# A change to a kernel

A Trainium2 kernel in Tile. Each change is traced through the code before it is run; then its result is given, and at the end why.

## The inputs

From the reference program:

~~~python
D_MODEL = 1024
BATCH = 1
SEQ = 512
DEPTH = 2
N_MIXERS = 2
N_NSA_LAYERS = (DEPTH + 1) // 2
N_RG_LAYERS = DEPTH // 2
EPS = 1e-6
NSA_HEADS = 16
NSA_GROUPS = 4
NSA_HPG = NSA_HEADS // NSA_GROUPS
HEAD_DIM = 64
CMP_STRIDE = 16
CMP_BLOCK = 2 * CMP_STRIDE
CMP_HIDDEN = 256
SEL_BLOCK = 64
SEL_TOP_N = 8
WINDOW = 512
Q_BLOCK = 128
N_BRANCH = 3
Q_DIM = NSA_HEADS * HEAD_DIM
KV_DIM = NSA_GROUPS * HEAD_DIM
NSA_IN = Q_DIM + 6 * KV_DIM + N_BRANCH * NSA_HEADS
RNN_WIDTH = 1408
RNN_BLOCKS = 16
RNN_BLOCK_W = RNN_WIDTH // RNN_BLOCKS
CONV_WIDTH = 4
RG_C = 8.0
FFN_HIDDEN = ((8 * D_MODEL // 3 + 255) // 256) * 256
kernel_name = "hybrid_nsa_rglru_block"
_drawn_inputs = setup_inputs
def setup_inputs(seed: int = 0) -> dict:
    key = jax.random.key(seed)
    ks = jax.random.split(key, 24)
    nrm = lambda k, shape, s: jax.random.normal(k, shape, jnp.float32) * s
    D, NN, NR = D_MODEL, N_NSA_LAYERS, N_RG_LAYERS
    a0 = jax.random.uniform(ks[20], (NR, RNN_WIDTH), jnp.float32, 0.9, 0.999)
    s0 = a0 ** (1.0 / RG_C)
    return {
        "x": nrm(ks[0], (BATCH, SEQ, D), 1.0),
        "c": nrm(ks[1], (BATCH, D), 1.0),
        "ada_w": nrm(ks[2], (DEPTH, D, 6 * D), 0.5 * D ** -0.5),
        "ada_b": nrm(ks[3], (DEPTH, 6 * D), 0.02),
        "norm1_g": 1.0 + nrm(ks[4], (DEPTH, D), 0.1),
        "norm2_g": 1.0 + nrm(ks[5], (DEPTH, D), 0.1),
        "nsa_w_in": nrm(ks[6], (NN, D, NSA_IN), D ** -0.5),
        "nsa_w_out": nrm(ks[7], (NN, Q_DIM, D), Q_DIM ** -0.5),
        "nsa_cmp_pos": nrm(ks[8], (NN, 2, CMP_BLOCK, HEAD_DIM), 0.1),
        "nsa_cmp_w1": nrm(ks[9], (NN, 2, CMP_BLOCK * HEAD_DIM, CMP_HIDDEN), (CMP_BLOCK * HEAD_DIM) ** -0.5),
        "nsa_cmp_w2": nrm(ks[10], (NN, 2, CMP_HIDDEN, HEAD_DIM), CMP_HIDDEN ** -0.5),
        "nsa_q_gain": 1.0 + nrm(ks[11], (NN, HEAD_DIM), 0.1),
        "nsa_k_gain": 1.0 + nrm(ks[12], (NN, N_BRANCH, HEAD_DIM), 0.1),
        "rg_w_in": nrm(ks[13], (NR, D, 2 * RNN_WIDTH), D ** -0.5),
        "rg_conv_w": nrm(ks[14], (NR, CONV_WIDTH, RNN_WIDTH), CONV_WIDTH ** -0.5),
        "rg_conv_b": nrm(ks[15], (NR, RNN_WIDTH), 0.02),
        "rg_w_a": nrm(ks[16], (NR, RNN_BLOCKS, RNN_BLOCK_W, RNN_BLOCK_W), RNN_BLOCK_W ** -0.5),
        "rg_b_a": nrm(ks[17], (NR, RNN_BLOCKS, RNN_BLOCK_W), 0.02),
        "rg_w_x": nrm(ks[18], (NR, RNN_BLOCKS, RNN_BLOCK_W, RNN_BLOCK_W), RNN_BLOCK_W ** -0.5),
        "rg_b_x": nrm(ks[19], (NR, RNN_BLOCKS, RNN_BLOCK_W), 0.02),
        "rg_lam": jnp.log(s0) - jnp.log1p(-s0),
        "rg_w_out": nrm(ks[21], (NR, RNN_WIDTH, D), RNN_WIDTH ** -0.5),
        "ffn_w_in": nrm(ks[22], (DEPTH, D, 2 * FFN_HIDDEN), D ** -0.5),
        "ffn_w_out": nrm(ks[23], (DEPTH, FFN_HIDDEN, D), FFN_HIDDEN ** -0.5),
    }
def setup_inputs(seed=0):
    import zlib
    import numpy as np
    out = dict(_drawn_inputs(seed))
    spreads = {}
    factors = {'nsa_cmp_pos': 5.393,
     'nsa_q_gain': 8.0,
     'nsa_k_gain': 8.0,
     'rg_conv_b': 2.905,
     'rg_b_a': 58.665,
     'rg_b_x': 23.326}
    for name, (base, spread) in spreads.items():
        noise = np.random.default_rng([zlib.crc32(name.encode()), seed]).standard_normal(out[name].shape)
        drawn = base * np.exp(spread * noise) if base else spread * noise
        out[name] = __import__('jax').numpy.asarray(drawn.astype(out[name].dtype))
    for name, factor in factors.items():
        out[name] = (out[name] * factor).astype(out[name].dtype)
    return out
~~~

## The kernel

This version passes the check below. Parts that the changes do not touch are left out, as marked.

~~~python
import numpy as np
from contextlib import ExitStack, contextmanager
from functools import partial
import concourse.bass as bass
import concourse.tile as tile
from concourse import mybir
F32 = mybir.dt.float32
F32R = mybir.dt.float32r
BF16 = mybir.dt.bfloat16
AF = mybir.ActivationFunctionType
OP = mybir.AluOpType
AX = mybir.AxisListType.X
PSUM = bass.MemoryType.PSUM
D = 1024
S = 512
KT = D // 128
NT = S // 128
ALL = slice(0, S)
HALVES = (slice(0, S // 2), slice(S // 2, S))
EPS = 1e-6
TINY = float(np.finfo(np.float32).tiny)
NEG = -1e30
GROUPS = 4
HPG = 4
HD = 64
NCMP = S // 16 - 1
RW = 1408
RT = RW // 128
BW = 88
FH = 2816
HT = FH // 128
def rg_order():
    order, edge = [], []
    for j in range(RT):
        ch = list(range(128 * j, 128 * j + 128))
        p, q = -(128 * j) % BW, (128 * j + 128) % BW
        edge.append((p, q))
        if j % 2 == 0:
            left, full, right = ch[:p], ch[p:128 - q], ch[128 - q:]
            ch = right + full[:64 - q] + left + full[64 - q:]
        order += ch
    return np.array(order), edge
RG_ORDER, RG_EDGE = rg_order()
def gate_sources(j):
    if j % 2:
        ends = [(j - 1, 0, RG_EDGE[j - 1][1]), (j + 1, 64, RG_EDGE[j + 1][0])]
        (k, r0, n), short = sorted(ends, key=lambda e: -e[2])
        return [[(j, 0, 128)], [(k, r0, -(-n // 32) * 32), short]]
    return [[(k, 0, 128)] for k in (j - 1, j, j + 1) if 0 <= k < RT]
VEC = {}
def _vec_layout():
    o = 0
    for name, n in (("ada_b", 96), ("n1", 16), ("n2", 16), ("cw", 44), ("cb", 11),
                    ("ba", 11), ("bx", 11), ("lam", 11), ("qg", 1), ("kg", 3), ("pos", 32)):
        VEC[name] = o
        o += n
    return o
NVEC = _vec_layout()
def step(name):
    def wrap(f):
        def run(self, *a, **k):
            with self.pri(name):
                return f(self, *a, **k)
        return run
    return wrap
class Split:
    def __init__(self, parts):
        self.parts = parts
    def __getitem__(self, s):
        for c, hi, lo in self.parts:
            if c.start <= s.start and s.stop <= c.stop:
                t = slice(s.start - c.start, s.stop - c.start)
                return hi[:, t], lo[:, t]
        raise IndexError(s)
class Build:
    def __init__(self, ctx, tc, ins, out):
        self.ctx, self.tc, self.nc = ctx, tc, tc.nc
        self.ins, self.out = ins, out
        pool = lambda name, **k: ctx.enter_context(tc.tile_pool(name=name, bufs=1, **k))
        self.const = pool("const")
        self.big = pool("big")
        self.wp = pool("wp")
        self.wk = pool("wk")
        self.ps = pool("ps", space=PSUM)
        self.rot = 0
    hold = None
    PRIORITY = {
        "ada1": -140, "ada2": -20, "ck": -60, "cmp": -60, "comb": 90, "exp": -170, "fill": -6, "first2": -40,
        "first4": -20, "gates": -60, "gproj": -25, "krms": -20, "kt": 60, "late": 30, "lo": -300, "max": 20,
        "mod1": -100, "mod2": 40, "mod3": -66, "nsc1": -41, "nsc2": -40, "pres3": -20, "psplit": 10, "pv": 15,
        "q": -9, "qk": -33, "qr": 20, "res": 140, "scale": 60, "scan": -300, "turn": -8, "up": -100, "ws2": -20
    }
    phase = 0
    @contextmanager
    def pri(self, name):
        off = self.PRIORITY.get(f"{name}{self.phase}", self.PRIORITY.get(name, 0))
        self.tc.cur_priority -= off
        yield
        self.tc.cur_priority += off
    SLOTS = {"A": 24, "B": 28, "K": 8, "T": 9}
    KW = 1056
    def slot(self, tag, dt=F32, name=None, w=512):
        t = self.big.tile([128, self.KW if tag == "K" else 512], dt, name=name or f"slot{tag}", tag=tag,
                          bufs=self.SLOTS[tag])
        return t[:, :w]
    def pair(self, dt=F32, name=None):
        t = self.slot("K", dt, name, 1024)
        return t[:, :512], t[:, 512:]
    BANKS = {"mm": 1, "sc": 3, "tr": 3, "pv": 1}
    ROT = ["mm", "sc", "tr", "sc", "tr", "sc", "tr", "pv"]
    TAGS = ["tr", "tr", "tr", "pv", "mm", "sc", "sc", "sc"]
    def bank(self, tag=None):
        if tag is None:
            tag = self.ROT[self.rot % 8]
            self.rot += 1
        return self.ps.tile([128, 512], F32, name="bank_" + tag, tag=tag, bufs=self.BANKS[tag])
    def setup(self):
        nc, c = self.nc, self.const
        row = self.raw(self.ins["c"], D)[:1]
        self.x, self.early = [], []
        for n in range(KT):
            self.x.append(self.slot("A", name="x"))
            nc.sync.dma_start(self.x[n], self.ins["x"][:, n])
            if n >= KT - 2:
                self.early.append(self.raw(self.ins["ada_w"][0, KT * (n - KT + 2)], D, True))
        self.vec = c.tile([128, NVEC], F32, name="vec")
        nc.sync.dma_start(self.vec, self.ins["vec"])
        self.ones = c.tile([128, 128], F32, name="ones")
        nc.vector.memset(self.ones, 1.0)
        self.cond = c.tile([128, D], F32, name="cond")
        b = [self.bank("sc") for _ in range(2)]
        self.idle_bank = self.bank("mm")
        nc.scalar.activation(self.cond[:, 0:1], self.ones[:, 0:1], AF.Silu)
        self.warm(8, self.ones)
        for h in range(2):
            nc.tensor.matmul(b[h], self.ones[:1], row[:, 512 * h:512 * h + 512], start=True, stop=True)
        for h in range(2):
            nc.scalar.activation(self.cond[:, 512 * h:512 * h + 512], b[h], AF.Silu)
        self.mhalf = c.tile([128, 16], F32, name="mhalf")
        nc.vector.memset(self.mhalf, -0.5)
        self.ident = c.tile([128, 128], F32, name="ident")
        nc.vector.memset(self.ident, 1.0)
        nc.gpsimd.affine_select(self.ident, self.ident, [[-1, 128]], OP.is_equal, 0.0, base=0,
                                channel_multiplier=1)
        self.identb = c.tile([128, 128], BF16, name="identb")
        nc.vector.tensor_copy(self.identb, self.ident)
        z = self.slot("T")
        nc.vector.memset(z, 0.0)
        nc.gpsimd.affine_select(z[:, 0:128], z[:, 0:128], [[-1, 128]], OP.is_ge, NEG, base=0,
                                channel_multiplier=1)
        for i in range(NT):
            s = z[:, 128 + 32 * i:160 + 32 * i]
            nc.gpsimd.affine_select(s, s, [[-16, 32]], OP.is_ge, NEG, base=128 * i - 31,
                                    channel_multiplier=1)
        m = self.mask = c.tile([128, 640], BF16, name="mask")
        nc.vector.memset(m[:, 416:544], 0.0)
        nc.vector.tensor_copy(m[:, 0:160], z[:, 0:160])
        for to in (160, 288):
            nc.vector.tensor_copy(m[:, to:to + 128], z[:, 0:128])
        nc.vector.tensor_copy(m[:, 544:640], z[:, 160:256])
        self.valid = c.tile([128, 1], F32, name="valid")
        nc.gpsimd.affine_select(self.valid, self.ones[:, 0:1], [[-1, 1]], OP.is_ge, 0.0, base=-31,
                                channel_multiplier=1)
        self.mod = {}
    def warm(self, n, src):
        for _ in range(n):
            self.nc.tensor.matmul(self.idle_bank[:, :128], self.ones, src[:, :128], start=True, stop=True)
    def load_x(self, behind):
        self.x = []
        for n in range(KT):
            self.x.append(self.slot("A", name="x"))
            d = self.nc.sync.dma_start(self.x[n], self.ins["x"][:, n])
            self.after(d.ins, behind.ins.name)
    def v(self, name, i, n=1):
        return self.vec[:, VEC[name] + i:VEC[name] + i + n]
    def raw(self, src, w, wide=False):
        t = self.slot("K", name="adaw", w=1024) if wide else self.wp.tile([128, 1024], F32, name="wraw", bufs=4)
        d = self.nc.sync.dma_start(t[:src.shape[0], :w], src)
        if self.hold is not None:
            self.after(d.ins, self.hold.ins.name)
        return t
    def behind(self):
        if self.todo:
            l, m, n = self.todo.pop(0)
            with self.pri("ada"):
                self.ada(l, m, n, self.behind_on)
    def chunk(self, src, w, how="av"):
        r = self.raw(src, w)
        cut = w // 2 if w == 560 else -(-w // 256) * 128
        parts = []
        for c in (slice(0, cut), slice(cut, w)):
            n = c.stop - c.start
            hi = self.wp.tile([128, 512], F32R, name="whi", bufs=6)[:, :n]
            lo = self.wp.tile([128, 512], F32R, name="wlo", bufs=6)[:, :n]
            with self.pri("ws"):
                self.split(r[:, c], hi, lo, how)
            parts.append((c, hi, lo))
        self.behind()
        return Split(parts)
    def split(self, full, hi, lo, how="av"):
        nc = self.nc
        if how[0] == "a":
            nc.scalar.activation(hi, full, AF.Copy)
        elif how[0] == "v":
            nc.vector.tensor_copy(hi, full)
        else:
            nc.gpsimd.tensor_scalar(hi, full, 1.0, 1.0, op0=OP.mult, op1=OP.mult)
        e = nc.vector if how[1] == "v" else nc.gpsimd
        e.tensor_tensor(lo, full, hi.bitcast(F32), op=OP.subtract)
    def mm3(self, out, w, x, first, last, **k):
        mm = partial(self.nc.tensor.matmul, **k)
        a = mm(out, w[0], x[0], start=first, stop=False)
        mm(out, w[0], x[1], start=False, stop=False)
        return a, mm(out, w[1], x[0], start=False, stop=last)
    def ada(self, l, m, n, engine, w=None):
        nc = self.nc
        if (l, m) not in self.mod:
            self.mod[l, m] = self.const.tile([128, KT], F32, name=f"mod{l}{m}")
        mod = self.mod[l, m][:, n:n + 1]
        if w is None:
            w = self.raw(self.ins["ada_w"][l, KT * m + n], D)
        done = engine.scalar_tensor_tensor(w, w, 1.0, self.cond, op0=OP.mult, op1=OP.mult, accum_out=mod)
        engine.tensor_tensor(mod, mod, self.v("ada_b", 48 * l + KT * m + n), op=OP.add)
        return done
    def rsqrt(self, v, n):
        r = self.wk.tile([128, 16], F32, name="rs_r", bufs=4)[:, :n]
        self.nc.gpsimd.tensor_tensor(r, v, self.mhalf[:, :n], op=OP.pow)
        return r
    def sq_add(self, n, engine, cs=ALL, apart=(KT - 1,)):
        nc = self.nc
        t = self.slot("T", name="sq")[:, cs]
        nc.scalar.activation(t, self.x[n][:, cs], AF.Square)
        if n == 0:
            self.sq[cs.start] = [t]
            if cs is ALL:
                self.sq[HALVES[1].start] = [t[:, HALVES[1]]]
        elif n in apart:
            self.sq[cs.start].append(t)
        else:
            s = self.sq[cs.start][-1][:, :cs.stop - cs.start]
            engine.tensor_tensor(s, s, t, op=OP.add)
    @step("nsc")
    def norm_scale(self, cs=ALL, behind=None, warm=None):
        nc = self.nc
        w = cs.stop - cs.start
        nt = w // 128
        R = self.bank()
        p = R[:, w:w + nt] if w < 512 else self.bank()[:, :nt]
        parts = self.sq[cs.start]
        for i, t in enumerate(parts):
            for j in range(nt):
                nc.tensor.matmul(p[:, j:j + 1], t[:, 128 * j:128 * j + 128], self.ones[:, 0:1],
                                 start=i == j == 0, stop=t is parts[-1] and j == nt - 1,
                                 skip_group_check=True)
        v = self.wk.tile([128, NT], F32, name="nv", bufs=2)[:, :nt]
        m = nc.vector.tensor_scalar(v, p, 1.0 / D, EPS, op0=OP.mult, op1=OP.add)
        if behind is not None:
            self.after(m.ins, behind.ins.name)
        r = self.rsqrt(v, nt)
        dg = self.slot("T")[:, :w].rearrange("p (a b) -> p a b", a=nt)
        d = nc.vector.tensor_tensor(dg, self.ident[:, None, :].to_broadcast([128, nt, 128]),
                                    r[:, :, None].to_broadcast([128, nt, 128]), op=OP.mult)
        if warm:
            self.after(d.ins, warm[0].ins.name)
            self.warm(warm[1], parts[-1])
        nc.tensor.matmul(R[:, :w], self.ones, dg.rearrange("p a b -> p (a b)"), start=True, stop=True)
        if warm:
            self.warm(warm[2], dg.rearrange("p a b -> p (a b)"))
        return R[:, :w]
    def hh_tile(self, n, R, A, B, cs=ALL, to=None):
        nc = self.nc
        t = self.slot("T")[:, cs]
        nc.vector.tensor_tensor(t, self.x[n][:, cs], R, op=OP.mult)
        nc.scalar.activation(t, t, AF.Identity, bias=B[:, n:n + 1], scale=A[:, n:n + 1])
        hi, lo = to or (self.slot("A", F32R, "hh"), self.slot("A", F32R, "hh"))
        self.split(t, hi[:, cs], lo[:, cs])
        return hi, lo
    @step("mod")
    def modulate(self, l, which, cs, R=None):
        if cs.start == 0:
            self.hh = [None] * KT
        if R is None:
            R = self.norm_scale(cs)
        A = self.make_A(l, which)
        for n in range(KT):
            self.hh[n] = self.hh_tile(n, R, A, self.mod[l, 0 if which == 1 else 3], cs, self.hh[n])
    @step("first")
    def first(self, src, ts):
        w = [self.chunk(src[t], 1024) for t in ts]
        p = [self.bank() for _ in w]
        for cs in HALVES:
            for k in range(KT):
                x = [t[:, cs] for t in self.hh[k]]
                for i in range(len(w)):
                    self.mm3(p[i][:, cs], w[i][128 * k:128 * k + 128], x, k == 0, k == KT - 1,
                             skip_group_check=True)
        return p
    def make_A(self, l, which, cols=slice(0, 8)):
        A = self.A.get((l, which))
        if A is None:
            A = self.A[l, which] = self.const.tile([128, 8], F32, name=f"A{l}{which}")
        o = VEC["n1" if which == 1 else "n2"] + 8 * l
        m = 1 if which == 1 else 4
        self.nc.vector.scalar_tensor_tensor(A[:, cols], self.mod[l, m][:, cols], 1.0,
                                            self.vec[:, o:o + 8][:, cols], op0=OP.add, op1=OP.mult)
        return A
    def residual(self, n, psum, gate, cs=ALL):
        x = self.x[n][:, cs]
        self.nc.vector.scalar_tensor_tensor(x, psum[:, cs], gate[:, n:n + 1], x, op0=OP.mult, op1=OP.add)
    def ffn(self, l, last):
        nc = self.nc
        self.behind_on = nc.vector
        if l == 0:
            self.todo += [(0, 5, n) for n in range(KT)] + [(1, m, n) for m in (1, 0, 2, 4, 3, 5) for n in range(KT)]
        src = self.ins["ffn_in"][l]
        early = dict(zip((0, HT, 1), self.first(src, (0, HT, 1))))
        if l == 0:
            self.rg_prepare()
        h = []
        for j in range(HT):
            p = []
            for t in (j, HT + j):
                if t not in early:
                    w = self.chunk(src[t], 1024)
                    early[t] = self.bank()
                    for k in range(KT):
                        self.mm3(early[t], w[128 * k:128 * k + 128], self.hh[k], k == 0, k == KT - 1)
                p.append(early[t])
            g = self.slot("T")
            nc.scalar.activation(g, p[0], AF.Silu)
            nc.vector.tensor_tensor(g, g, p[1], op=OP.mult)
            hi, lo = self.pair(F32R, "h") if j >= HT - 8 else (self.slot("B", F32R, "h"), self.slot("B", F32R, "h"))
            self.split(g, hi, lo)
            h.append((hi, lo))
        self.project_out(self.ins["ffn_out"][l], h, self.mod[l, 5], None if last else (1, 1))
    def project_out(self, src, h, gate, then):
        K = len(h)
        step = 1 if K > 16 else 2
        for n0 in list(range(0, KT - step)) + [KT - step]:
            ns = range(n0, n0 + (step if n0 == KT - step else 1))
            b = [self.bank() for _ in ns]
            w = {}
            for cs in HALVES if len(b) == KT - n0 and then is not None else (ALL,):
                for n, p in zip(ns, b):
                    for k in range(K):
                        if (n, k // 8) not in w:
                            k0 = k - k % 8
                            c = slice(128 * k0, 128 * min(k0 + 8, K))
                            w[n, k // 8] = self.chunk(src[n, :, c], c.stop - c.start)
                        o = 128 * (k % 8)
                        self.mm3(p[:, cs], w[n, k // 8][o:o + 128], [t[:, cs] for t in h[k]],
                                 k == 0, k == K - 1, skip_group_check=True)
                    with self.pri("pres"):
                        self.residual(n, p, gate, cs)
                    if then is None:
                        self.nc.sync.dma_start(self.out[n][:, cs], self.x[n][:, cs])
                    else:
                        self.sq_add(n, self.nc.gpsimd, cs)
                if cs is not ALL and then is not None:
                    if cs.start == 0:
                        while self.todo:
                            self.behind()
                    self.modulate(*then, cs)
    def nsa(self):
        nc, tc = self.nc, self.tc
        for n in range(KT):
            self.sq_add(n, nc.vector, apart=range(1, KT))
        first, last = [self.ada(0, m, 0, nc.vector, self.early[m]) for m in (0, 1)]
        R = self.norm_scale(behind=first, warm=(last, 6, 6))
        with tc.tile_pool(name="nsa", bufs=1) as np_:
            self.np_ = np_
            self.V, self.qs, self.oT, self.cells, self.ends = {}, {}, {}, [], []
            self.gates = np_.tile([128, NT, 48], F32, name="gates")
            self.qg = np_.tile([128, 1], F32, name="qg")
            nc.vector.tensor_scalar(self.qg, self.v("qg", 0), HD ** -0.5, None, op0=OP.mult)
            hh = self.hh = []
            cb = [self.bank(t) for t in self.TAGS[:4]]
            wb = [self.bank(t) for t in self.TAGS[4:]]
            for k in range(KT):
                for m in (0, 1) if k else ():
                    self.ada(0, m, k, nc.vector, self.raw(self.ins["ada_w"][0, KT * m + k], D, True))
                A = self.make_A(0, 1, slice(k, k + 1))
                hh.append(self.hh_tile(k, R, A, self.mod[0, 0]))
                w = self.chunk(self.ins["nsa_w1"][k], 1024)
                for t in range(4):
                    s = slice(128 * t, 128 * t + 128)
                    self.mm3(cb[t], w[s], hh[k], k == 0, k == KT - 1)
                for i in range(NT):
                    s = slice(128 * i, 128 * i + 128)
                    self.mm3(wb[i], (hh[k][0][:, s], hh[k][1][:, s]),
                             w[512:1024], k == 0, k == KT - 1)
            self.K = {g: [self.slot("K", F32R, f"K{g}", self.KW) for _ in range(2)] for g in range(GROUPS)}
            self.todo += [(0, m, n) for m in (2, 4, 3) for n in range(KT)]
            self.behind_on = nc.vector
            ct = [self.slot("T", name="ct") for _ in cb]
            for t, b in zip(ct, cb):
                nc.scalar.activation(t, b, AF.Copy)
            wr = self.key_rms([b[:, :256] for b in wb])
            self.values([b[:, 256:] for b in wb], "w")
            s1 = self.sel(1, self.TAGS[:4])
            kn = self.key_norm([b[:, :256] for b in wb], wr)
            self.values([b[:, :256] for b in s1], "s")
            s0 = self.sel(0, self.TAGS[4:])
            self.key_tiles(kn, "w")
            sr = self.key_rms([b[:, :256] for b in s0])
            flat = [self.blocks(0, ct[:2], nc.vector), self.blocks(1, ct[2:], nc.scalar)]
            hid = [self.compress(0, flat[0])]
            kn2 = self.key_norm([b[:, :256] for b in s0], sr)
            hid.append(self.compress(1, flat[1]))
            self.key_tiles(kn2, "s")
            q = [self.queries(0, ("sc", "sc"))]
            ck = self.compressed(0, hid[0])
            self.compressed(1, hid[1])
            for g in range(1, GROUPS - 1):
                q.append(self.queries(g, ("pv", "mm") if g % 2 else ("sc", "sc")))
                if g == 1:
                    self.compressed_keys(ck)
                self.query_tiles(g - 1, q[g - 1])
            self.late = {1: lambda: q.append(self.queries(3, ("pv", "mm"))),
                         0: lambda: self.query_tiles(2, q[2]),
                         3: lambda: self.query_tiles(3, q[3])}
            self.phase = 1
            self.attention()
    def after(self, later, earlier):
        self.tc.add_manual_dep(later, earlier, mybir.DependencyInfo(
            mybir.DependencyClass.NoSync, mybir.DependencyReason.DATA), reason="order")
    @step("krms")
    def key_rms(self, banks):
        nc = self.nc
        ss = self.wk.tile([128, NT, GROUPS], F32, name="kss")
        for i in range(NT):
            t = self.slot("T")
            nc.scalar.activation(t[:, :256], banks[i], AF.Square)
            nc.vector.tensor_reduce(ss[:, i], t[:, :256].rearrange("p (g d) -> p g d", g=GROUPS),
                                    axis=AX, op=OP.add)
        v = self.wk.tile([128, 16], F32, name="kv", bufs=4)[:, :16]
        nc.vector.tensor_scalar(v, ss.rearrange("p a b -> p (a b)"), 1.0 / HD, EPS,
                                op0=OP.mult, op1=OP.add)
        return self.rsqrt(v, 16).rearrange("p (a b) -> p a b", a=NT)
    def key_norm(self, banks, r):
        nc = self.nc
        kn = []
        for i in range(NT):
            t = self.slot("T", name="kn")
            nc.vector.tensor_tensor(
                t.rearrange("p (g e d) -> p g e d", g=GROUPS, e=2),
                banks[i].rearrange("p (g d) -> p g d", g=GROUPS)[:, :, None, :]
                .to_broadcast([128, GROUPS, 2, HD]),
                r[:, i, :, None, None].to_broadcast([128, GROUPS, 2, HD]), op=OP.mult)
            kn.append(t)
        return kn
    def values(self, banks, br):
        nc = self.nc
        for i in range(NT):
            V = self.V[br, i] = self.slot("B", F32R, "V").rearrange("p (g d) -> p g d", g=GROUPS)
            src = banks[i].rearrange("p (g d) -> p g d", g=GROUPS)
            nc.scalar.activation(V[:, :, 0:HD], src, AF.Copy)
            nc.vector.tensor_tensor(V[:, :, HD:], src, V[:, :, 0:HD].bitcast(F32), op=OP.subtract)
    @step("kt")
    def key_tiles(self, kn, br):
        for g in range(GROUPS):
            p = self.bank("tr")
            for i in range(NT):
                col = 3 - i if br == "w" else i
                self.nc.tensor.transpose(p[:, 128 * col:128 * col + 128],
                                         kn[i][:, 128 * g:128 * g + 128], self.ident)
            self.keys(g, slice(0, 512) if br == "w" else slice(544, 1056), p, 2 if br == "w" else 1)
    def keys(self, g, cols, psum, gi):
        nc = self.nc
        gain = self.v("kg", gi)
        hi, lo = (t[:, cols] for t in self.K[g])
        nc.scalar.activation(hi, psum, AF.Copy, scale=gain)
        nc.vector.scalar_tensor_tensor(lo, psum, gain, hi.bitcast(F32), op0=OP.mult, op1=OP.subtract)
    def blocks(self, kv, ct, engine):
        nc = self.nc
# ... lines 476 to 481 left out
        for gt in range(2):
            src = ct[gt].rearrange("p (c r) -> p r c", r=16)
            for gp in range(2):
                ph = slice(64 * gp, 64 * gp + 64)
                for jp in range(2):
                    for q in range(4):
                        r0 = 8 * (q % 2) + jp
                        dst = fs[q][64 * jp:64 * jp + 64, :, 2 * gt + gp, :NCMP]
                        full = src[ph, r0:r0 + 7:2, q // 2:q // 2 + NCMP]
                        if engine is nc.scalar:
                            nc.scalar.activation(dst, full, AF.Copy)
                        else:
# ... lines 494 to 496 left out
    def compress(self, kv, flat):
        nc = self.nc
        b = self.bank("tr")
        for c in range(4):
            w = self.raw(self.ins["cmp_w1"][kv, c], 1024)
            for j in range(4):
                for m in range(2):
                    nc.tensor.matmul(b[:, 128 * m:128 * m + 128],
                                     w[:, 256 * j + 128 * m:256 * j + 128 * m + 128],
                                     flat[c][:, j].rearrange("p g c -> p (g c)"),
                                     start=c == j == m == 0, stop=c == j == 3 and m == 1,
                                     skip_group_check=True)
        bias = self.wk.tile([128, 2], F32, name="cb", bufs=2)
        hid = self.slot("T")[:, :256].rearrange("p (m c) -> p m c", m=2)
# ... lines 511 to 514 left out
    def compressed(self, kv, hid):
# ... lines 516 to 520 left out
        for m in range(2):
            nc.tensor.matmul(o[:, :HD], hid[:, m], self.cw2[:, kv, m], start=m == 0, stop=m == 1)
        t = self.slot("T")
        if kv == 0:
            ss = self.wk.tile([128, 1], F32, name="css", bufs=1)
            nc.scalar.activation(t[:, :HD], o[:, :HD], AF.Square, accum_out=ss)
            v = self.wk.tile([128, 1], F32, name="cv", bufs=1)
# ... lines 528 to 533 left out
        V = V2[0:32]
        for g in range(GROUPS):
            nc.scalar.activation(t[0:32, HD * g:HD * g + HD], o[32 * g:32 * g + 32, :HD], AF.Copy)
        src = t[0:32, :256].rearrange("p (g d) -> p g d", g=GROUPS)
        self.split(src, V[:, :, :HD], V[:, :, HD:])
        nc.scalar.activation(V2[32:64], V.bitcast(F32), AF.Copy)
    @step("ck")
    def compressed_keys(self, kn):
        p = self.bank("tr")
        self.nc.tensor.transpose(p[:, :128], kn, self.ident)
        for g in range(GROUPS):
            self.keys(g, slice(512, 544), p[:, 32 * g:32 * g + 32], 0)
    def sel(self, half, tags):
# ... lines 547 to 556 left out
        for i in range(NT):
            nc.scalar.activation(self.gates[:, i, 24 * half:24 * half + 24], nb[i][:, 256:280], AF.Sigmoid)
        return nb
    @step("q")
    def queries(self, g, tags):
        qb = [self.bank(t) for t in tags]
        for k in range(KT):
            if k % 4 == 0:
                w = self.chunk(self.ins["nsa_wq"][g, k // 4], 1024, "av")
            cs = slice(256 * (k % 4), 256 * (k % 4) + 256)
            for i in range(NT):
                s = slice(128 * i, 128 * i + 128)
                self.mm3(qb[i // 2][:, 256 * (i % 2):256 * (i % 2) + 256],
                         (self.hh[k][0][:, s], self.hh[k][1][:, s]), w[cs], k == 0 and i % 2 == 0,
                         k == KT - 1 and i % 2 == 1, skip_group_check=True)
        return [self.query_rms(b) for b in qb]
    @step("qr")
    def query_rms(self, b):
        nc = self.nc
        ss = self.wk.tile([128, 2, HPG], F32, name="qss", bufs=1)
        t = self.slot("T")
        nc.scalar.activation(t, b, AF.Square)
        nc.vector.tensor_reduce(ss, t.rearrange("p (i h d) -> p i h d", i=2, h=HPG), axis=AX, op=OP.add)
        v = self.wk.tile([128, 16], F32, name="kv", bufs=4)[:, :8]
        nc.vector.tensor_scalar(v, ss.rearrange("p a b -> p (a b)"), 1.0 / HD, EPS,
                                op0=OP.mult, op1=OP.add)
        return b, self.rsqrt(v, 8).rearrange("p (a b) -> p a b", a=2)
    def query_norm(self, b, r):
        t = self.slot("T", name="qn")
        self.nc.vector.tensor_tensor(t.rearrange("p (i h d) -> p i h d", i=2, h=HPG),
                                     b.rearrange("p (i h d) -> p i h d", i=2, h=HPG),
                                     r[:, :, :, None].to_broadcast([128, 2, HPG, HD]), op=OP.mult)
        return t
    def query_tiles(self, g, qn):
        nc = self.nc
        for j, t in enumerate([self.query_norm(*b) for b in qn]):
            p = self.bank("tr")
            for a in range(4):
                nc.tensor.transpose(p[:, 128 * a:128 * a + 128], t[:, 128 * a:128 * a + 128], self.ident)
            for i in range(2):
                q = self.slot("B", F32R, "qs").rearrange("p (h t) -> p h t", h=HPG)
# ... lines 598 to 604 left out
    ORDER = (3, 0, 2, 1)
    ORDER_LAST = (0, 1, 3, 2)
    LEAD = 3
    def items(self):
        for g in range(GROUPS):
            for i in self.ORDER if g < GROUPS - 1 else self.ORDER_LAST:
                parts = [[("c", "s", "w")], [("c", "w"), ("s",)], [("c", "w"), ("s",)], [("c",), ("w",), ("s",)]][i]
                for x, brs in enumerate(parts):
                    yield g, i, brs, x == 0, x == len(parts) - 1
    def attention(self):
# ... lines 615 to 618 left out
        for t, (g, i, brs, first, last) in enumerate(items):
            while ahead < min(t + self.LEAD + 1, len(items)):
                wait = self.room(*items[ahead][1:3])
                if wait is None:
                    break
                P[ahead] = self.softmax(*items[ahead][:3], wait)
                if ahead in self.late:
                    with self.pri("late"):
                        self.late[ahead]()
                ahead += 1
            if first and 2 * g not in self.oT:
                tag = "A" if g == 0 else "B"
                for a in range(2):
# ... lines 632 to 635 left out
            if last:
                with self.pri("comb"):
                    self.combine(g, i, o)
                if i == self.ORDER[-1]:
# ... lines 640 to 645 left out
            if fill and (t % 3 == 0 or g == GROUPS - 1):
                with self.pri("fill"):
                    for _ in fill[0]:
                        break
# ... lines 650 to 654 left out
        while self.todo:
            self.behind()
        R = self.norm_scale(HALVES[0])
        for _ in self.w_out_last(HALVES[1]):
# ... lines 659 to 661 left out
    def combine(self, g, i, o):
# ... lines 663 to 670 left out
        for a in range(2):
            ts = slice(128 * i, 128 * i + 128)
            with self.pri("lo"):
                self.split(ful[:, a], self.oT[2 * g + a][0][:, ts], self.oT[2 * g + a][1][:, ts], "ag")
    def softmax(self, g, i, brs, behind):
        nc, mm = self.nc, self.nc.tensor.matmul
        q = self.qs[g, i]
        L = 128 * (i + 1)
        nb = len(brs)
        nm, sm, r = (self.np_.tile([128, 12], F32, name=x, tag=x, bufs=6)[:, :HPG * nb]
                     .rearrange("p (h b) -> p h b", h=HPG) for x in ("nm", "sm", "rr"))
        P, cell = {}, {}
        pc = self.np_.tile([128, HPG, 32], F32, name="pc", bufs=2) if "c" in brs else None
# ... lines 684 to 699 left out
        for h in range(HPG):
            bank = banks[0][0] if brs == ("c",) and h else self.bank("sc")
            b = bank[:, 32 * h:32 * h + 32] if brs == ("c",) else bank[:, :n]
            one = brs == ("c",)
            with self.pri("qk"):
                m = mm(b, q[:, h], kh[:, ks], start=h == 0 or not one, stop=False, skip_group_check=one)
                if behind:
                    self.after(m.ins, self.ends[behind - 1].ins.name)
                mm(b, q[:, h], kl[:, ks], start=False, stop=False, skip_group_check=one)
                for x, (c, at) in enumerate(masks):
                    mm(b[:, c], self.identb, self.mask[:, at:at + c.stop - c.start], start=False,
                       stop=x == len(masks) - 1)
            banks.append((bank, b))
            if not one:
                self.exps(h, b, cols, brs, P, cell, pc, nm, sm, L)
        if brs == ("c",):
            mm(bank[:, :128], self.identb, self.mask[:, None, 608:640].to_broadcast([128, HPG, 32]),
               start=False, stop=True, skip_group_check=True)
            for h, (_, b) in enumerate(banks):
                self.exps(h, b, cols, brs, P, cell, pc, nm, sm, L)
        gates = self.gates[:, i, 12 * g:12 * g + 12].rearrange("p (h b) -> p h b", h=HPG)
        gates = gates[:, :, {("c",): slice(0, 1), ("s",): slice(1, 2), ("w",): slice(2, 3),
                             ("c", "w"): slice(0, 3, 2), ("c", "s", "w"): slice(0, 3)}[brs]]
        with self.pri("scale"):
            nc.vector.tensor_scalar(sm, sm, TINY, None, op0=OP.max)
            nc.vector.reciprocal(r, sm)
            nc.vector.tensor_tensor(r, r, gates, op=OP.mult)
            for x, br in enumerate(brs):
                if br == "c":
# ... lines 729 to 737 left out
    def exps(self, h, b, cols, brs, P, cell, pc, nm, sm, L):
        nc = self.nc
        for x, br in enumerate(brs):
# ... lines 741 to 747 left out
            P[br, h] = dst
            with self.pri("max"):
                nc.vector.tensor_reduce(nm[:, h, x:x + 1], b[:, cols[br]] if len(brs) > 1 else b, axis=AX,
                                        op=OP.max, negate=True)
            with self.pri("exp"):
                nc.scalar.activation(dst, b[:, cols[br]] if len(brs) > 1 else b, AF.Exp, bias=nm[:, h, x:x + 1],
                                     accum_out=sm[:, h, x:x + 1])
    def room(self, i, brs):
        cells = (len(brs) - ("c" in brs)) * -(-HPG // (512 // (128 * (i + 1))))
        t = len(self.cells) - 1
        cap = 16 if t < 15 else 12
        held = cells
        while t >= 0 and held + self.cells[t] <= cap:
            held += self.cells[t]
            t -= 1
        if t >= len(self.ends):
            return None
        self.cells.append(cells)
        return t + 1
    def weigh(self, g, i, brs, P, o, first, last):
        nc, mm = self.nc, self.nc.tensor.matmul
        units = []
        for br in brs:
# ... lines 771 to 776 left out
        for u, (n, srcs, V) in enumerate(units):
            with self.pri("turn"):
                t = self.bank("tr")
                for h in range(HPG):
                    nc.tensor.transpose(t[:n, 128 * h:128 * h + 128], srcs[h], self.ident)
            ph = self.slot("T", F32R, "ph")
            if n == 32:
                with self.pri("psplit"):
                    self.split(t[:32], ph[:32], ph[32:64])
                with self.pri("pv"):
                    end = mm(o, V[:, g], ph[:64], start=first and u == 0, stop=last and u == len(units) - 1)
                continue
            pl = self.slot("T", F32R, "pl")
            with self.pri("psplit"):
                self.split(t, ph, pl)
            with self.pri("pv"):
                mm(o, V[:, g], ph, start=first and u == 0, stop=False)
                end = mm(o, V[:, g], pl, start=False, stop=last and u == len(units) - 1)
        self.ends.append(end)
    def w_out(self, part):
        k0, kn = ((0, 4), (4, 2))[part]
        per = 8 // kn
        for n0 in range(0, KT, per):
# ... lines 800 to 803 left out
            for n in range(n0, n0 + per):
                b = self.bank("mm")
                for k in range(kn):
                    o = 128 * (kn * (n - n0) + k)
                    self.mm3(b, w[o:o + 128], self.oT[k0 + k], k == 0, k == kn - 1)
                with self.pri("res"):
                    self.residual(n, b, self.mod[0, 2])
    def w_out_last(self, cs):
        if cs.start == 0:
            self.wl = [self.chunk(self.ins["nsa_wo"][6 + c], 1024) for c in range(2)]
        for n in range(KT):
            if n % 2 == 0:
                yield
            b = self.bank("mm" if cs.start == 0 else None)
            for k in range(2):
                o = 128 * (2 * (n % 4) + k)
                self.mm3(b[:, cs], self.wl[n // 4][o:o + 128], [t[:, cs] for t in self.oT[6 + k]], k == 0, k == 1)
            self.residual(n, b, self.mod[0, 2], cs)
            self.sq_add(n, self.nc.gpsimd, cs)
    def rg_prepare(self):
# ... lines 824 to 840 left out
        nc.vector.tensor_tensor(s, s, w, op=OP.mult)
        nc.vector.tensor_scalar(e, lam, -1.0, 0.0, op0=OP.mult, op1=OP.max)
        nc.vector.scalar_tensor_tensor(e, s, 2.0, e, op0=OP.mult, op1=OP.add)
        self.sp_neg = c.tile([128, RT], F32, name="sp_neg")
        self.sp_pos = c.tile([128, RT], F32, name="sp_pos")
        nc.vector.tensor_scalar(self.sp_neg, e, -8.0, None, op0=OP.mult)
        nc.vector.tensor_scalar(self.sp_pos, e, 8.0, None, op0=OP.mult)
    def rg(self):
        nc, tc = self.nc, self.tc
        src = self.ins["rg_in"]
        early = dict(zip((RT, RT + 1, RT + 2), self.first(src, (RT, RT + 1, RT + 2))))
        def project(t):
            if t in early:
                return early[t]
            w = self.chunk(src[t], 1024)
            b = self.bank()
            for k in range(KT):
                s = slice(128 * k, 128 * k + 128)
                self.mm3(b, w[s], self.hh[k], k == 0, k == KT - 1)
            return b
        u, us, r, iu, vv = {}, {}, {}, {}, {}
        def conv(j):
            b = project(RT + j)
            up = self.slot("T")
            with self.pri("up"):
                nc.scalar.activation(up, b, AF.Copy)
            u[j] = self.slot("B", name="u")
# ... lines 868 to 874 left out
        pos = 0
        def gates(j):
            ks = gate_sources(j)
            n = len(ks)
            o = sum(len(gate_sources(i)) for i in range(j)) * 256
            w = self.chunk(self.ins["rg_g"][:, o:o + 256 * n], 256 * n)
            xs = []
            for src in ks:
                if len(src) == 1:
                    xs.append((128, us[src[0][0]]))
                    continue
                edge = self.pair(F32R, "edge")
                at = 0
                for k, r0, rn in src:
                    for to, full in zip(edge, us[k]):
                        nc.gpsimd.tensor_scalar(to[at:at + rn], full[r0:r0 + rn].bitcast(F32), 1.0, 1.0,
# ... lines 891 to 911 left out
        for j in range(RT):
            conv(j)
            while done < RT and (j == RT - 1 or min(done + 1, RT - 1) < j):
                with self.pri("gates"):
                    end = gates(done)
                done += 1
        with self.pri("gproj"):
            gb = [project(j) for j in range(8)]
        for j in range(RT):
            e = nc.scalar.activation(r[j], r[j], AF.Exp, scale=self.sp_neg[:, j:j + 1])
            self.after(e.ins, end.ins.name)
            t = self.slot("T")
            nc.scalar.activation(t, r[j], AF.Square)
            nc.vector.scalar_tensor_tensor(vv[j], t, 1.0, vv[j], op0=OP.add, op1=OP.mult)
        end = e
        for j in range(RT):
            e = nc.scalar.activation(vv[j], vv[j], AF.Sqrt)
            self.after(e.ins, end.ins.name)
            with self.pri("scan"):
                nc.vector.tensor_tensor(vv[j], vv[j], u[j], op=OP.mult)
                nc.vector.tensor_tensor_scan(vv[j], r[j], vv[j], 0.0, op0=OP.mult, op1=OP.add)
        end = e
        y = []
        for j in range(RT):
            b = gb[j] if j < 8 else project(j)
            g = self.slot("B", name="g")
            e = nc.scalar.activation(g, b, AF.Gelu_apprx_tanh)
            self.after(e.ins, end.ins.name)
            nc.vector.tensor_tensor(g, g, vv[j], op=OP.mult)
            hi = self.slot("B", F32R, "yh")
            lo = self.slot("B", F32R, "yl")
            self.split(g, hi, lo)
            y.append((hi, lo))
        self.project_out(self.ins["rg_out"][0], y, self.mod[1, 2], (1, 2))
    def run(self):
        self.A = {}
        self.todo = []
        self.sq = {}
        self.setup()
        self.nsa()
        self.phase = 2
        self.ffn(0, False)
        self.phase = 3
        self.rg()
        self.phase = 4
        self.ffn(1, True)
def body(tc, ins, out):
    with ExitStack() as ctx:
        Build(ctx, tc, ins, out).run()
def tiles(w):
    K, N = w.shape
    return np.ascontiguousarray(w.reshape(K // 128, 128, N // 128, 128).transpose(2, 1, 0, 3)
                                .reshape(N // 128, 128, K))
def rows(w, per):
    K, N = w.shape
    return np.ascontiguousarray(w.reshape(K // 128 // per, per, 128, N).transpose(0, 2, 1, 3)
                                .reshape(K // 128 // per, 128, per * N))
def cols(v):
    return v.reshape(-1, 128).T
def layout(inp):
# ... lines 972 to 982 left out
    o["c"] = np.ascontiguousarray(a["c"])
    o["ada_w"] = np.ascontiguousarray(a["ada_w"].transpose(0, 2, 1).reshape(2, 6 * KT, 128, D))
    w = a["nsa_w_in"][0]
    o["nsa_w1"] = rows(np.concatenate([w[:, 1024:1536], w[:, 2048:2560]], axis=1), 1)
# ... lines 987 to 1006 left out
    for j in range(RT):
        for b in big:
            for src in gate_sources(j):
                w = np.concatenate([b[128 * k + r0:128 * k + r0 + rn, 128 * j:128 * j + 128] for k, r0, rn in src])
                g.append(np.pad(w, ((0, 128 - len(w)), (0, 0))))
    o["rg_g"] = np.ascontiguousarray(np.concatenate(g, axis=1))
# ... lines 1013 to 1015 left out
def kernel(**inputs):
# ... lines 1017 to 1020 left out
    ins = {k: nc.dram_tensor(f"in_{k}", v.shape, mybir.dt.from_np(v.dtype), kind="ExternalInput").ap()
           for k, v in arrays.items()}
    out = nc.dram_tensor("out_0", (KT, 128, S), F32, kind="ExternalOutput").ap()
    with tile.TileContext(nc) as tc:
        body(tc, ins, out)
    r = run_bass_kernel_spmd(nc, [{f"in_{k}": v for k, v in arrays.items()}], core_ids=[0])
# ... lines 1027 to 1029 left out
~~~

## The check

Each version is built for the chip and then run in the instruction-level simulator with its race detector on. The run must end, and the outputs must be finite and agree with the reference within bounds. A version can fail by a data race, a semaphore race, a deadlock, NaN or inf, wrong values, a read of memory that it has not written, or a refusal by the build. The simulator fills memory that was never written with NaN and refuses most reads of bytes that still belong to an earlier tile. Tile gives a tile its slot at its first write; tiles of one tag take their slots in the order in which the code first writes them, while other ready work may be reordered; a deadlock over slots is found when the kernel is built.

## Change 1, to the kernel above

~~~diff
--- before.py
+++ after.py
@@ -162,9 +162,11 @@
         nc.gpsimd.affine_select(self.valid, self.ones[:, 0:1], [[-1, 1]], OP.is_ge, 0.0, base=-31,
                                 channel_multiplier=1)
         self.mod = {}
-    def warm(self, n, src):
+    def warm(self, n, src, behind=None):
         for _ in range(n):
-            self.nc.tensor.matmul(self.idle_bank[:, :128], self.ones, src[:, :128], start=True, stop=True)
+            m = self.nc.tensor.matmul(self.idle_bank[:, :128], self.ones, src[:, :128], start=True, stop=True)
+            if behind is not None:
+                self.after(m.ins, behind.ins.name)
     def load_x(self, behind):
         self.x = []
         for n in range(KT):
@@ -263,14 +265,16 @@
         if warm:
             self.after(d.ins, warm[0].ins.name)
             self.warm(warm[1], parts[-1])
-        nc.tensor.matmul(R[:, :w], self.ones, dg.rearrange("p a b -> p (a b)"), start=True, stop=True)
+        m = nc.tensor.matmul(R[:, :w], self.ones, dg.rearrange("p a b -> p (a b)"), start=True, stop=True)
         if warm:
-            self.warm(warm[2], dg.rearrange("p a b -> p (a b)"))
+            self.warm(warm[2], dg.rearrange("p a b -> p (a b)"), m)
         return R[:, :w]
     def hh_tile(self, n, R, A, B, cs=ALL, to=None):
         nc = self.nc
         t = self.slot("T")[:, cs]
-        nc.vector.tensor_tensor(t, self.x[n][:, cs], R, op=OP.mult)
+        d = nc.vector.tensor_tensor(t, self.x[n][:, cs], R, op=OP.mult)
+        if n == 0:
+            self.first_hh = d
         nc.scalar.activation(t, t, AF.Identity, bias=B[:, n:n + 1], scale=A[:, n:n + 1])
         hi, lo = to or (self.slot("A", F32R, "hh"), self.slot("A", F32R, "hh"))
         self.split(t, hi[:, cs], lo[:, cs])
@@ -378,7 +382,9 @@
             wb = [self.bank(t) for t in self.TAGS[4:]]
             for k in range(KT):
                 for m in (0, 1) if k else ():
-                    self.ada(0, m, k, nc.vector, self.raw(self.ins["ada_w"][0, KT * m + k], D, True))
+                    d = self.ada(0, m, k, nc.vector, self.raw(self.ins["ada_w"][0, KT * m + k], D, True))
+                    if k == 1:
+                        self.after(d.ins, self.first_hh.ins.name)
                 A = self.make_A(0, 1, slice(k, k + 1))
                 hh.append(self.hh_tile(k, R, A, self.mod[0, 0]))
                 w = self.chunk(self.ins["nsa_w1"][k], 1024)
~~~

### Trace

**Step 1. The hunks in order.**
- Hunk 1: `warm` gains `behind=None`. Each of its matmuls into `self.idle_bank[:, :128]` (PSUM, tag "mm") may take an order edge after `behind`.
- Hunk 2: in `norm_scale` the broadcast matmul into `R[:, :w]` is named `m`, and the second warm call passes `m` as `behind`.
- Hunk 3: in `hh_tile` the multiply by `R` is named `d`, and for `n == 0` it is kept as `self.first_hh`. It writes a "T" slot.
- Hunk 4: in `nsa`, for `k == 1`, both `ada` products take an edge after `self.first_hh`. They touch "K" slots and `mod` columns.

No shape, index, pool size or operand changes. The new edges come from `after`, of class NoSync, so they constrain order and add no semaphore of their own.

**Step 2. Names and handles.** `after(later, earlier)` needs an instruction and a name.
- `m.ins` from a matmul is already used in `softmax`, and `d.ins` from `tensor_tensor` is already used in `norm_scale`.
- `ada` returns `done`, whose `.ins` already serves as `warm[0].ins` and `behind.ins`.
- `self.first_hh` is set at k=0 by `hh.append(self.hh_tile(k, R, A, self.mod[0, 0]))`. At k=0 the `ada` loop runs over `()`, so its first read, at k=1, comes after its write.
- The call in `setup`, `self.warm(8, self.ones)`, leaves `behind` as None.

Nothing is undefined, and no new operand needs an engine check.

**Step 3. Hunk 4: can the vector edge close a cycle?** The later instructions are the `scalar_tensor_tensor` of `ada(0, 0, 1)` and `ada(0, 1, 1)` on VectorE. The earlier one is `tensor_tensor(t, self.x[0][:, cs], R, ...)`, also VectorE. What does `first_hh` need? It needs `x[0]`, `R` and a "T" slot.

"T" has 9 slots. In code order `z` takes one. `sq_add` with `apart=range(1, KT)` then keeps eight separate squares, for nine in all, and `dg` is the tenth. `dg` waits for a slot to be released; the last readers of `z` are the mask copies in `setup`. The `t` of `hh_tile(0)` waits for another. The squares are read by the column-sum matmuls, and `parts[-1]` is also read by the first six warm matmuls. None of these needs a k=1 `ada`.

"K" has 8 slots: two `early` tiles, then two per k. The tiles for k=1 to 3 fill the remaining six. The k=4 tiles wait on the `early` tiles, which are read by the k=0 `ada` calls. Those precede `dg`: `first` through `self.after(m.ins, behind.ins.name)`, since `dg` needs `v`, and `last` through `self.after(d.ins, warm[0].ins.name)`. So the vector edge points forward and adds no loop by itself. It does require `first_hh`, and so `R`, to be reachable.

**Step 4. Hunks 1 and 2: which banks are involved?** The tags have to be followed by hand.
- `BANKS = {"mm": 1, "sc": 3, "tr": 3, "pv": 1}`: eight banks in total, only one of them "mm". Each is `[128, 512]` fp32, a full 2 KiB bank, and the Trainium skill's PSUM page gives eight per partition.
- `setup` takes `b = [self.bank("sc") for _ in range(2)]` and `self.idle_bank = self.bank("mm")`. Explicit tags do not advance `self.rot`, so it stays 0.
- `idle_bank` is first written by `self.warm(8, self.ones)` in `setup`, and takes the only "mm" slot there.
- `nsa` begins with `sq_add` and `ada`, neither of which asks for a bank.
- `norm_scale` runs with `cs=ALL`: `R = self.bank()` reads `ROT[0]`, which is "mm". Since w is 512, `p` comes from another `self.bank()`, with `ROT[1]`, which is "sc".

So `R` and `idle_bank` share a tag that has one slot. `R` is first written by the matmul now called `m`, and at that write it needs the slot.

**Step 5. When is the slot of `idle_bank` free?** Its release depends on all its accessors. They are the 8 matmuls in `setup`, the 6 from `self.warm(warm[1], parts[-1])`, and the 6 from `self.warm(warm[2], dg..., m)`, since `warm=(last, 6, 6)`. The last six are written in the code after `m`.

Would that already block the old code? There, the last six read only `self.ones` and `dg` and write `idle_bank`. None of those depends on `R`. With `m` not ready for lack of a slot, the scheduler could place the six ready matmuls first, release `idle_bank`, give the slot to `R`, and then issue `m`. Other ready work may be reordered, and first-write order within "mm" (`idle_bank`, then `R`) is kept. That explains how the old version completed.

**Step 6. The new edges in that picture.** The new call passes `m`, so in the loop `self.after(m.ins, behind.ins.name)` runs for each of the six, where the inner `m` is the warm matmul and `behind` is the `R` matmul. First trip: warm matmul 1 must follow the `R` matmul. Middle trip, number 3, and the last, number 6: the same edge. Now:
- the `R` matmul waits for the single "mm" slot;
- that slot waits for the release of `idle_bank`;
- the release waits for the six final warm matmuls;
- each of those waits for the `R` matmul.

The loop is closed. Does NoSync soften it? No: an order edge within the TensorE queue still holds the warm matmuls behind the `R` matmul when the schedule is made. Can `R` land in another bank? No: `ROT[0]` is "mm" and `"mm": 1`. Could the bank be released early? No later line reassigns the handle, and the six accessors are recorded uses of that tile.

**Step 7. Remaining places.** The later `norm_scale` calls (`modulate` and the end of `attention`) pass no `warm`, so their added matmul name is inert. `hh_tile` under `modulate` only overwrites `self.first_hh`, which is not read again. `cb` and `wb`, which also want the "mm" bank through `TAGS[4]`, come after `R` and cannot ease the loop. The left-out lines do not bear on `setup`, `norm_scale` or the start of `nsa`.

**Step 8. Forecast.** The new vector edges look harmless. The edge from the `R` matmul to the last six warm matmuls meets a one-slot tag shared by `R` and `idle_bank`, and makes a cycle that no schedule can avoid. It comes near the start of the kernel and should be found while slots are allocated at build, before any value is computed. The expected result is a deadlock over the "mm" slot.

Verdict before the run: it deadlocks (chance of passing: 3 in 100).

### Result

The version deadlocked.

~~~text
DeadlockException: Deadlock detected!
Tile bank_mm_167 (needed by I-213, InstMatmult from kernel.py::268) is waiting for a slot of tag 'mm' of pool 'ps' (bufs=1); all of that tag's slots are held by bank_mm_99.
Tile whi_395 (needed by I-397, InstActivation from kernel.py::205) is waiting for a slot of tag 'whi' (without tag= or offset=, a tile's tag is its name) of pool 'wp' (bufs=6); all of that tag's slots are held by whi_245, whi_249, whi_295, whi_299, whi_345, whi_349.
Tile wraw_593 (needed by I-594, InstDMACopy from kernel.py::180) is waiting for a slot of tag 'wraw' (without tag= or offset=, a tile's tag is its name) of pool 'wp' (bufs=4); all of that tag's slots are held by wraw_393, wraw_443, wraw_493, wraw_543.
If the tiles on a line above must be live at the same time, raise bufs= for their tag or give some of them another tag.
  line 1030, in kernel: with tile.TileContext(nc) as tc:
~~~

## Trying a fix

Step 6 found this cycle: `bank_mm_167` is `R`, first written by I-213 at line 268, and `bank_mm_99` is `idle_bank`, holding the only 'mm' slot (bufs=1). The 'whi' and 'wraw' lines follow from it. `idle_bank` needs a tag that `R` does not use.

~~~diff
--- before.py
+++ after.py
@@ -130,5 +130,5 @@
         self.cond = c.tile([128, D], F32, name="cond")
         b = [self.bank("sc") for _ in range(2)]
-        self.idle_bank = self.bank("mm")
+        self.idle_bank = self.bank("pv")
         nc.scalar.activation(self.cond[:, 0:1], self.ones[:, 0:1], AF.Silu)
         self.warm(8, self.ones)
~~~

`R` finds 'mm' free, so its matmul no longer waits for the six warm matmuls ordered behind it. The next 'pv' tile is `cb[3]`; it waits for those matmuls, and none of them needs `cb[3]`. The bank total stays eight and both new edges survive. The remaining risk is a second stall around `first_hh`, hidden so far, but it needs only `x[0]`, `R` and a released "T" slot. A pass is likely. Chance of passing: 92 in 100.

The patched version passed the check.

The run confirms that moving `idle_bank` to "pv" removes the deadlock, and that no second stall hides behind it around `first_hh`; the patched version was not run on a chip. The patch cures the fault for the check and keeps all of the change. In the patched version `cb[3]` must wait for the last six warm matmuls. No other printed place needs mending.

## Why change 1 failed

A tile's slot is released only after every recorded use. An order edge that puts one of those uses behind the first write of the tag's next tile closes a cycle when no other slot of the tag can be released for that write, as with a one-slot tag. That rule rests on `BANKS`, the edge in `warm` and the message. Before the change the last six warm matmuls carried no such edge: they read only `ones` and `dg`, so they could be scheduled first and release the bank for `R`.

On a chip. The build stops while the instructions are being ordered, so no program exists and nothing reaches a chip.

The trace in hindsight. The forecast was right. Steps 4 to 6 decided it and hold. One side remark in step 7 is false: `cb` takes `TAGS[:4]`, three "tr" banks and one "pv", so only `wb` wants the "mm" bank through `TAGS[4]`; nothing in the verdict rested on it.

Step 5's account of how the version before the change escaped is an inference, in agreement with that version's pass. The doubt about the edges after `first_hh` is settled: the patched version keeps them, together with the edges behind the `R` matmul, and passes. No deciding step rested on left-out lines.

To carry over. When an order edge is added after an instruction that first writes a tile, or after one that waits on that write, check whether the instruction being held back is a remaining use of an earlier tile in the same tag, or one that such a use waits for, and whether that tag has a slot to spare.
